# A change to a kernel

A Trainium2 kernel in raw Bass. Each change is traced through the code before it is run; then its result is given, and at the end why.

## The inputs

From the reference program:

~~~python
D_MODEL = 1024
BATCH = 1
SEQ = 256
DEPTH = 1
HEAD_DIM = D_MODEL // 8
DN_HEADS = 4
DN_DK = HEAD_DIM
DN_DV = HEAD_DIM
DN_CONV = 4
DN_CHUNK = 64
FOX_HEADS = 4
FOX_HD = HEAD_DIM
FOX_BLOCK = 128
MOE_EXPERTS = 32
MOE_TOPK = 4
MOE_FF = D_MODEL
MOE_BLOCK = 128
SWIGLU_LIMIT = 7.0
SWIGLU_ALPHA = 1.702
N_MOD = 6
RMS_EPS = 1e-6
L2_EPS = 1e-6
DN_QKV = DN_HEADS * (2 * DN_DK + DN_DV)
DN_W = DN_HEADS * DN_DV
FOX_W = FOX_HEADS * FOX_HD
IN_SIZES = (DN_QKV, DN_W, DN_HEADS, DN_HEADS, 3 * FOX_W, FOX_HEADS, D_MODEL, D_MODEL)
N_IN = sum(IN_SIZES)
kernel_name = "hybrid_deltanet_fox_moe_adaln"
_drawn_inputs = setup_inputs
def setup_inputs(seed: int = 0) -> dict:
    key = jax.random.key(seed)
    ks = jax.random.split(key, 24)
    f32 = jnp.float32
    nrm = jax.random.normal
    x = nrm(ks[0], (BATCH, SEQ, D_MODEL), f32)
    c = nrm(ks[1], (BATCH, D_MODEL), f32)
    w_ada = nrm(ks[2], (DEPTH, D_MODEL, N_MOD * D_MODEL), f32) * (0.5 * D_MODEL ** -0.5)
    b_ada = 0.02 * nrm(ks[3], (DEPTH, N_MOD * D_MODEL), f32)
    g_norm1 = 1.0 + 0.02 * nrm(ks[4], (DEPTH, D_MODEL), f32)
    w_in = nrm(ks[5], (DEPTH, D_MODEL, N_IN), f32) * D_MODEL ** -0.5
    conv_w = nrm(ks[6], (DEPTH, DN_CONV, DN_QKV), f32) * DN_CONV ** -0.5
    a_log = jnp.log(jax.random.uniform(ks[7], (DEPTH, DN_HEADS), f32, 1.0, 16.0))
    dt = jnp.exp(jax.random.uniform(ks[8], (DEPTH, DN_HEADS), f32, math.log(1e-3), math.log(1e-1)))
    dt_bias = jnp.log(jnp.expm1(dt))
    g_onorm = 1.0 + 0.02 * nrm(ks[9], (DEPTH, DN_DV), f32)
    b_fgate = jax.random.uniform(ks[10], (DEPTH, FOX_HEADS), f32, 1.0, 4.0)
    w_o_delta = nrm(ks[11], (DEPTH, DN_W, D_MODEL), f32) * DN_W ** -0.5
    w_o_fox = nrm(ks[12], (DEPTH, FOX_W, D_MODEL), f32) * FOX_W ** -0.5
    w_out = nrm(ks[13], (DEPTH, D_MODEL, D_MODEL), f32) * D_MODEL ** -0.5
    g_norm2 = 1.0 + 0.02 * nrm(ks[14], (DEPTH, D_MODEL), f32)
    w_router = nrm(ks[15], (DEPTH, D_MODEL, MOE_EXPERTS), f32) * D_MODEL ** -0.5
    b_router = 0.01 * nrm(ks[16], (DEPTH, MOE_EXPERTS), f32)
    w_gate_up = nrm(ks[17], (DEPTH, MOE_EXPERTS, D_MODEL, 2 * MOE_FF), f32) * D_MODEL ** -0.5
    b_gate_up = 0.01 * nrm(ks[18], (DEPTH, MOE_EXPERTS, 2 * MOE_FF), f32)
    w_down = nrm(ks[19], (DEPTH, MOE_EXPERTS, MOE_FF, D_MODEL), f32) * MOE_FF ** -0.5
    b_down = 0.01 * nrm(ks[20], (DEPTH, MOE_EXPERTS, D_MODEL), f32)
    g_final = 1.0 + 0.02 * nrm(ks[21], (D_MODEL,), f32)
    return {"x": x, "c": c, "w_ada": w_ada, "b_ada": b_ada, "g_norm1": g_norm1, "w_in": w_in,
            "conv_w": conv_w, "a_log": a_log, "dt_bias": dt_bias, "g_onorm": g_onorm, "b_fgate": b_fgate,
            "w_o_delta": w_o_delta, "w_o_fox": w_o_fox, "w_out": w_out, "g_norm2": g_norm2,
            "w_router": w_router, "b_router": b_router, "w_gate_up": w_gate_up, "b_gate_up": b_gate_up,
            "w_down": w_down, "b_down": b_down, "g_final": g_final}
def setup_inputs(seed=0):
    import zlib
    import numpy as np
    out = dict(_drawn_inputs(seed))
    spreads = {}
    factors = {'g_norm1': 2.874,
     'g_onorm': 4.882,
     'b_gate_up': 55.644,
     'b_down': 64.0,
     'g_final': 7.412,
     'g_norm2': 6.842,
     'b_router': 7.585}
    for name, (base, spread) in spreads.items():
        noise = np.random.default_rng([zlib.crc32(name.encode()), seed]).standard_normal(out[name].shape)
        drawn = base * np.exp(spread * noise) if base else spread * noise
        out[name] = __import__('jax').numpy.asarray(drawn.astype(out[name].dtype))
    for name, factor in factors.items():
        out[name] = (out[name] * factor).astype(out[name].dtype)
    return out
~~~

## The kernel

This version passes the check below. Parts that the changes do not touch are left out, as marked.

~~~python
from contextlib import ExitStack
import concourse.bass as bass
from concourse import mybir
F32 = mybir.dt.float32
U32 = mybir.dt.uint32
ALU = mybir.AluOpType
ACT = mybir.ActivationFunctionType
AX = mybir.AxisListType
P = 128
BIG = 1e30
def mask_columns():
    kept = [("ident", P), ("iota_slot", 64), ("iota_expert", 32), ("rms_eps", 1), ("ones", P), ("before", P)]
# ... lines 13 to 23 left out
def layer_kernel(nc, x, c, w_ada, b_ada, g_norm1, w_in, conv_w, a_log, dt_bias, g_onorm, b_fgate,
                 w_o_delta, w_o_fox, w_out, g_norm2, w_router, b_router, w_gate_up, b_gate_up,
                 w_down, b_down, g_final, kept_masks, early_masks, out):
    T, D = x.shape[1], x.shape[2]
    KD = D // P
    TT = T // P
    HD = g_onorm.shape[1]
    H = a_log.shape[1]
    CH = 64
# ... lines 33 to 38 left out
    SCALE = float(HD) ** -0.5
# ... lines 40 to 42 left out
    NSTREAM = 8
    LEVELS = 6
# ... lines 45 to 52 left out
    with ExitStack() as ctx:
# ... lines 54 to 56 left out
        ps = ctx.enter_context(nc.psum_tensor("ps", [P, 8, 512], F32))
        sems = {}
        def S(name):
            if name not in sems:
                sems[name] = ctx.enter_context(nc.semaphore(name))
            return sems[name]
# ... lines 63 to 82 left out
        mod = keep(o + 128, 48)
# ... lines 84 to 91 left out
        merged = keep(4096, 2048).rearrange("p (k n) -> p k n", k=KD)
# ... lines 93 to 97 left out
        fox_p0 = keep(0, 512).rearrange("p (h n) -> p h n", h=H)
        fox_p1 = keep(512, 1024).rearrange("p (h n) -> p h n", h=H)
        fox_e0 = keep(2048, 512).rearrange("p (h n) -> p h n", h=H)
        fox_e1 = keep(2560, 1024).rearrange("p (h n) -> p h n", h=H)
        fox_pt0 = keep(2048, 1024).rearrange("p (h n) -> p h n", h=H)
        fox_pt1 = keep(3072, 512).rearrange("p (h n) -> p h n", h=H)
        gates = arena(0, 4096).rearrange("p (m n) -> p m n", n=T)
# ... lines 105 to 108 left out
        qn, kn, vT = qkv[:, 0:4, :], qkv[:, 4:8, :], qkv[:, 8:12, :]
        fqk = arena(11300, 2048).rearrange("p (m n) -> p m n", n=T)
        fv = arena(13348, 1024).rearrange("p (t n) -> p t n", t=TT)
# ... lines 112 to 116 left out
        attn_t = arena(21412, 1024).rearrange("p (t h n) -> p t h n", t=TT, h=H)
# ... lines 118 to 121 left out
        Xm = arena(16292, 1024).rearrange("p (t h n) -> p t h n", t=TT, h=H)
# ... lines 123 to 125 left out
        u_sb = dec_l
        w_t = dec_a
        state = Lm[:, 0]
        vnew = Mm
        o_sb = Rm
        exg = keep(o + 1193, 1024).rearrange("p (h n) -> p h n", h=H)
        oaT = arena(12324, 1024).rearrange("p (h n) -> p h n", h=H)
        obT = arena(11300, 1024).rearrange("p (h n) -> p h n", h=H)
# ... lines 134 to 139 left out
        ident = km("ident")
# ... lines 141 to 153 left out
        eg = sm(16).rearrange("p (h n) -> p h n", h=H)
        A1, A2 = sm(8), sm(8)
        fmax, fsum = sm(8).rearrange("p (t h) -> p t h", t=TT), sm(8).rearrange("p (t h) -> p t h", t=TT)
# ... lines 157 to 173 left out
        def vec(name, i=0, n=1):
            return vecs[:, BCVEC[name] + i:BCVEC[name] + i + n]
# ... lines 176 to 182 left out
        def wait_past_first(eng, sem, count):
            if not (isinstance(count, int) and count == 0):
                eng.wait_ge(sem, count)
        def bank(b, a=0, n=512):
            return ps[:, b, a:a + n]
# ... lines 188 to 191 left out
            return win3[:, :, col:col + 256], ("p (k n) -> p k n", dict(k=KD))
        def rows_unit(w, r0, kk):
            return (w[0, r0:r0 + kk * P, :].rearrange("(k p) n -> p k n", p=P), ("p (k n) -> p k n", dict(k=kk)))
        UNITS = [("ada0", k, ada_unit(0, k)) for k in range(KD)]
        UNITS += [("dn", u, win_unit(256 * u)) for u in range(6)]
        UNITS += [("fqk", u, win_unit(COL_FOX + 256 * u)) for u in range(4)]
        UNITS += [("fv", u, win_unit(COL_FOX + 2 * W + 256 * u)) for u in range(2)]
        UNITS += [("z", u, win_unit(COL_Z + 256 * u)) for u in range(2)]
# ... lines 200 to 207 stand in the diff
        def unit_sb(n):
            return ring[:, n % NSTREAM, :]
        def unit_arrived(pe, name, i):
            n = UNIT_AT[(name, i)]
            pe.wait_ge(S(f"slot_in{n % NSTREAM}"), 16 * (n // NSTREAM + 1))
            return unit_sb(n)
        STREAMED = [16 * len(range(k, NUNITS, NSTREAM)) for k in range(NSTREAM)] + [0] * 12
        def expert_chunk_sem(u):
# ... lines 216 to 218 left out
        def _(sp):
            def stream(n):
                _, _, (src, view) = UNITS[n]
                if n >= NSTREAM:
                    sp.wait_ge(S("unit_used"), n - NSTREAM + 1)
# ... lines 224 to 226 left out
                sp.dma_start(dst, src).then_inc(S(f"slot_in{n % NSTREAM}"), 16)
            stream(0)
            sp.dma_start(masks_kept, kept_masks).then_inc(S("small_in"), 16)
            sp.dma_start(vrows[0:8, :], c[0].rearrange("(k p) -> k p", p=P)).then_inc(S("small_in"), 16)
            sp.dma_start(vrows[8:56, :], b_ada[0].rearrange("(k p) -> k p", p=P)).then_inc(S("small_in"), 16)
            sp.dma_start(vrows[56:64, :], g_norm1[0].rearrange("(k p) -> k p", p=P)).then_inc(S("small_in"), 16)
            sp.dma_start(vrows[64:72, :], g_norm2[0].rearrange("(k p) -> k p", p=P)).then_inc(S("small_in"), 16)
            sp.dma_start(vrows[72:120, :], conv_w[0].rearrange("j (k p) -> (j k) p", p=P)).then_inc(S("small_in"), 16)
            sp.dma_start(vrows[120:121, :], g_onorm).then_inc(S("small_in"), 16)
            sp.dma_start(xtok, x[0].rearrange("(t p) d -> p t d", p=P)).then_inc(S("x_in"), 16)
            for n in range(1, NUNITS):
                stream(n)
            def load_gu(e, par, k):
                sp.dma_start(ring[:, par * KD + k, :], w_gate_up[0, e, k * P:(k + 1) * P, :]).then_inc(
                    expert_chunk_sem(par * KD + k), 16)
            def load_dn(e, j):
                sp.dma_start(ring[:, 16 + j, :].rearrange("p (k n) -> p k n", k=2),
                             w_down[0, e, j * 256:(j + 1) * 256, :].rearrange("(k p) n -> p k n", p=P)).then_inc(
                    expert_chunk_sem(16 + j), 16)
# ... lines 246 to 254 stand in the diff
                load_gu(1, 1, k)
            sp.wait_ge(S("out_ps"), 4)
            for k in (2, 3, 4, 5):
                load_gu(0, 0, k)
            for k in range(4, KD):
                load_gu(1, 1, k)
            def next_gu(I, i, par, ks=range(KD)):
                for k in ks:
                    sp.wait_ge(S("gu_used"), I * 16 + (par * KD - 16 + k + 1))
                    load_gu(i * 2 + par, par, k)
            def next_dn(I, i, par):
                for j in range(4):
                    sp.wait_ge(S("dn_used"), I * 8 + (par * 4 - 4 + j + 1))
# ... lines 268 to 289 left out
            sp.wait_ge(S("gu_used"), n * (16 * PAIRS) + (16 * PAIRS - 8))
            sp.dma_start(flat[:, 0:1024], g_final.partition_broadcast(P)).then_inc(S("gfin_in"), 16)
        @block.tensor
        def _(pe):
            def mm(dst, lhsT, rhs, start, stop):
                return pe.matmul(dst, lhsT, rhs, start=start, stop=stop, skip_group_check=True)
            pe.wait_ge(S("small_in"), 112)
            pe.transpose(bank(7, 0, 121), vrows[0:121, :], ident[0:121, 0:121]).then_inc(S("vecs_t"), 1)
# ... lines 298 to 303 left out
            def ada(part, b, ks=range(KD)):
                for k in ks:
                    w = unit_arrived(pe, f"ada{part}", k)
                    for q in range(4):
                        last = mm(ps[32 * q:32 * q + 32, b, :], cb[:, k, :], w[:, 512 * q:512 * q + 512],
                                  k == 0, k == KD - 1)
                    last.then_inc(S("unit_used"), 1)
            def mod_transposes(part, b):
                pe.wait_ge(S("mod_rows_sb"), part + 1)
                for s in range(4):
                    last = pe.transpose(bank(b, s * P, P), mod_rows[:, s * P:(s + 1) * P], ident)
                last.then_inc(S("mod_cols_ps"), 1)
            pe.wait_ge(S("cb_ready"), 1)
            ada(0, 4, range(5))
            pe.wait_ge(S("xsq_ready"), 1)
            for k in range(KD):
                last = mm(bank(5, 0, T), km("ones"), tmp.rearrange("p (k n) -> p k n", k=KD)[:, k, :],
                          k == 0, k == KD - 1)
            last.then_inc(S("xss_ps"), 1)
            ada(0, 4, range(5, KD))
# ... lines 324 to 344 stand in the diff
            for k in range(KD):
                last = mm(ps[0:12, 2, 0:T], wsmall[:, k, :], hT[:, k, :], k == 0, k == KD - 1)
            last.then_inc(S("small_ps"), 1)
            project("fqk", 0)
            pe.wait_ge(S("small_t_ready"), 1)
            for t in range(TT):
                last = pe.transpose(bank(2, 256 + 12 * t, 12), small_t[0:12, t * P:(t + 1) * P], ident[0:12, 0:12])
            last.then_inc(S("small_ps"), 1)
            project("fqk", 1)
# ... lines 354 to 405 left out
            for t in range(TT):
                for h in range(H):
                    last = mm(bank(3 + t, h * P, P), kn[:, h, t * P:(t + 1) * P], qn[:, h, t * P:(t + 1) * P],
# ... lines 409 to 411 left out
            ada(1, 5)
            mod_transposes(1, 6)
            pe.wait_ge(S("X1_ready"), 1)
            for t in range(TT):
                for h in range(H):
                    last = pe.transpose(bank((2, 7)[t], h * P, P), Xm[:, t, h, :], ident)
            last.then_inc(S("U1_ps"), 1)
            project("gates", 0)
            pe.wait_ge(S("mod_cols_taken"), 2)
            pe.wait_ge(S("attn_ready"), 1)
# ... lines 422 to 443 stand in the diff
            last.then_inc(S("uw_ps"), 1)
            for t in range(TT):
# ... lines 446 to 516 stand in the diff
                for m in (2 * g, 2 * g + 1):
                    for k in range(KD):
                        last = mm(bank((5, 6, 7, 4)[g], (m % 2) * T, T), wo[k // 2][:, k % 2, m * P:(m + 1) * P],
                                  merged[:, k, :], k == 0, k == KD - 1)
                last.then_inc(S("out_ps"), 1)
            for k in range(KD):
                if k % 2 == 0:
                    pe.wait_ge(S("xsq_ready"), k // 2 + 2)
                last = mm(bank(5, 0, T), km("ones"), x1sq[:, k, :], k == 0, k == KD - 1)
            last.then_inc(S("xss_ps"), 1)
            pe.wait_ge(S("gt2b_ready"), 1)
            for k in range(KD):
                last = mm(bank(6 + k // 4, (k % 4) * P, P), gt2b[:, k, :], ident, True, True)
# ... lines 530 to 663 left out
        def _(act):
            chain = [0]
            def link(ins):
                chain[0] += 1
                ins.then_inc(S("act_chain"), 1)
                act.wait_ge(S("act_chain"), chain[0])
# ... lines 670 to 684 left out
            A(rstd, rstd, ACT.Exp, scale=-0.5).then_inc(S("rstd_ready"), 1)
# ... lines 686 to 689 left out
            nproj = [0]
            def take(name, u):
                n = nproj[0]
                nproj[0] += 1
                act.wait_ge(S("unit_used"), UNIT_AT[(name, u)] + 1)
                src = bank(n % 2).rearrange("p (m n) -> p m n", m=2)
                f = {"z": ACT.Silu, "gates": ACT.Sigmoid}.get(name, ACT.Copy)
                if name == "fv":
                    dst = fv[:, :, 256 * u:256 * u + 256]
                elif name == "dn":
                    dst = raw[:, 2 * u:2 * u + 2, 3:RAW]
                else:
                    dst = {"fqk": fqk, "z": zT, "gates": gates}[name][:, 2 * u:2 * u + 2, :]
                A(dst, src, f).then_inc(S("proj_taken"), 1)
# ... lines 704 to 709 left out
            A(small_t[0:12, :], ps[0:12, 2, 0:T], ACT.Copy).then_inc(S("small_t_ready"), 1)
# ... lines 711 to 720 left out
            A(e8, ab8, ACT.Exp, scale=-1.0).then_inc(S("e8_ready"), 1)
# ... lines 722 to 732 left out
            A(eg, exg[:, :, CH - 1:T:CH], ACT.Copy).then_inc(S("exg_ready"), 1)
            for half in range(2):
# ... lines 735 to 737 left out
                A(dst[:, 512:1024], bank(7), ACT.Ln, bias=km("rms_eps")).then_inc(S("qk_ss_taken"), 1)
                act.wait_ge(S("qk_ss_taken"), half + 1)
                A(dst, dst, ACT.Exp, scale=-0.5).then_inc(S("qk_rstd"), 1)
                take("fv", half)
            act.wait_ge(S("cums_taken"), 1)
            link(A(bx, cums[:, 0, :, 0:H], ACT.Exp))
            A(kdf, cums[:, 1, :, 0:H], ACT.Exp).then_inc(S("bx_ready"), 1)
            act.wait_ge(S("dec_ready"), 1)
            A(dec_l, dec_l, ACT.Exp, scale=-1.0)
            A(dec_a, dec_a, ACT.Exp).then_inc(S("decay_ready"), 1)
            take("z", 0)
            take("z", 1)
            take("gates", 0)
            for s in range(1, LEVELS):
# ... lines 752 to 780 stand in the diff
                    last = A(u_sb[:, t, h, :], bank(3 + t, h * P, P), ACT.Square,
                             accum_out=oss[:, t, h:h + 1])
            link(last)
            link(A(oss, oss, ACT.Ln, scale=1.0 / HD, bias=km("rms_eps")))
            A(oss, oss, ACT.Exp, scale=-0.5).then_inc(S("oss_ready"), 1)
            for g in range(4):
                act.wait_ge(S("x1_ready"), g + 1)
                A(x1sq[:, 2 * g:2 * g + 2, :], xT[:, 2 * g:2 * g + 2, :], ACT.Square).then_inc(S("xsq_ready"), 1)
            act.wait_ge(S("xss_ps"), 2)
            link(A(rs2, bank(5, 0, T), ACT.Ln, scale=1.0 / D, bias=km("rms_eps")))
            A(rs2, rs2, ACT.Exp, scale=-0.5).then_inc(S("rstd_ready"), 1)
            act.wait_ge(S("h2_scaled"), 1)
            for k in range(4):
                last = A(merged[:, k, :], merged[:, k, :], ACT.Identity, scale=A2[:, k:k + 1],
                         bias=mod[:, 24 + k:25 + k])
            last.then_inc(S("h2T_low"), 1)
            act.wait_ge(S("gt2_ps"), 1)
            A(gt2_row.rearrange("p (b n) -> p b n", b=2), ps[:, 6:8, :], ACT.Copy).then_inc(S("gt2_taken"), 1)
            act.wait_ge(S("logits_ps"), 1)
            A(small_t[0:E, :], ps[0:E, 5, 0:T], ACT.Copy).then_inc(S("logits_t_ready"), 1)
            for t in range(TT):
                act.wait_ge(S("h2tok_ps"), t + 1)
                A(h2tok[:, t, :].rearrange("p (b n) -> p b n", b=2), ps[:, 6:8, :], ACT.Copy).then_inc(
                    S("h2tok_taken"), 1)
            act.wait_ge(S("top_ready"), 1)
            for t in range(TT):
                last = A(top8[:, t, 0:TOPK], top8[:, t, 0:TOPK], ACT.Exp, bias=ssum[:, t:t + 1],
                         accum_out=ssum[:, 2 + t:3 + t])
            last.then_inc(S("top_exp"), 1)
            def take_xg(n):
                act.wait_ge(S("xg_ps"), n)
                A(xg[:, 0:4, :], bank(7).rearrange("p (k n) -> p k n", k=4), ACT.Copy).then_inc(S("xg_ready"), 1)
            def expert(i, par, more):
# ... lines 814 to 819 left out
                A(act_t, bank(7), ACT.Copy).then_inc(S("act_t_ready"), 1)
# ... lines 821 to 833 left out
            for t in range(TT):
# ... lines 835 to 838 left out
                link(A(x2sq[:, t, :].rearrange("p (b n) -> p b n", b=2), ps[:, 2 * t:2 * t + 2, :], ACT.Square,
                       accum_out=oss[:, 0, t:t + 1]))
                A(oss[:, 1, t:t + 1], oss[:, 0, t:t + 1], ACT.Sqrt, scale=1.0 / D, bias=km("rms_eps")).then_inc(
# ... lines 842 to 847 left out
        def _(dve):
            chain = [0]
            def link(ins):
                chain[0] += 1
                ins.then_inc(S("dve_chain"), 1)
                dve.wait_ge(S("dve_chain"), chain[0])
            TTn, TS, STT, CP = dve.tensor_tensor, dve.tensor_scalar, dve.scalar_tensor_tensor, dve.tensor_copy
# ... lines 855 to 857 left out
            CP(cb, vecs[:, 0:KD].unsqueeze(2).to_broadcast([P, KD, 32])).then_inc(S("cb_ready"), 1)
            dve.wait_ge(S("x_t"), 2)
            CP(xTf[:, 0:1024].rearrange("p (b n) -> p b n", b=2), ps[:, 0:2, :]).then_inc(S("xT_half"), 1)
# ... lines 861 to 864 left out
            def take_mod(part, b):
                dve.wait_ge(S("mod_cols_ps"), part + 1)
                m = mod[:, 16 * part:16 * part + 16].rearrange("p (i s) -> p i s", i=4)
                src = bank(b).rearrange("p (s i r) -> p i s r", s=4, i=4)[:, :, :, 0]
                bb = vec("b_ada", 16 * part, 16).rearrange("p (i s) -> p i s", i=4)
                ins = TTn(m, src, bb, ALU.add)
                ins.then_inc(S("mod_cols_taken"), 1)
                dve.wait_ge(S("mod_cols_taken"), part + 1)
            def take_mod_rows(part, b):
                dve.wait_ge(S("unit_used"), UNIT_AT[(f"ada{part}", KD - 1)] + 1)
                CP(mod_rows, bank(b)).then_inc(S("mod_rows_sb"), 1)
            take_mod_rows(0, 4)
            take_mod(0, 6)
            ins = STT(A1, mod[:, 8:16], 1.0, vec("g1", 0, KD), ALU.add, ALU.mult)
            ins.then_inc(S("A1_ready"), 1)
# ... lines 880 to 884 left out
            for u in range(6):
                dve.wait_ge(S("proj_taken"), u + 1)
# ... lines 887 to 898 left out
            ins = CP(s12, bank(2, 256, 24).rearrange("p (t c) -> p t c", t=TT))
            ins.then_inc(S("s12_ready"), 1)
# ... lines 901 to 905 left out
            STT(ab8, y8, -1.0, y8, ALU.mult, ALU.max).then_inc(S("y8_ready"), 1)
            dve.wait_ge(S("e8_ready"), 1)
            ins = TS(u8, e8, 1.0, None, ALU.add)
            ins.then_inc(S("u8_ready"), 1)
# ... lines 910 to 917 left out
            ins = TS(g8[:, :, 4:8], y8[:, :, 4:8], -1.0, None, ALU.mult)
            ins.then_inc(S("g8_ready"), 1)
            dve.wait_ge(S("g8_ready"), 1)
            CP(gb, g8.unsqueeze(3).to_broadcast([P, TT, 2 * H, P])).then_inc(S("gb_ready"), 1)
            dve.wait_ge(S("cums_ps"), 1)
            ins = CP(cums.rearrange("p a t h -> p (a t h)"), bank(2, 288, 48))
            ins.then_inc(S("cums_taken"), 1)
            dve.wait_ge(S("cums_taken"), 1)
            for half in range(2):
# ... lines 927 to 929 left out
                if half == 0:
                    STT(v, v, SCALE, r, ALU.mult, ALU.mult).then_inc(S("unit_qk"), 1)
                else:
                    TTn(v, v, r, ALU.mult).then_inc(S("unit_qk"), 1)
# ... lines 934 to 974 left out
            def level(s):
                for t in range(TT):
                    last = TTn(Mm[:, t], Lm[:, t], em(f"level{s}").unsqueeze(1).to_broadcast([P, H, P]), ALU.mult)
                return last
            link(level(0))
            for t in range(TT):
                last = TTn(Xm[:, t], ident.unsqueeze(1).to_broadcast([P, H, P]), Mm[:, t], ALU.subtract)
            last.then_inc(S("X1_ready"), 1)
            dve.wait_ge(S("X1_ready"), 1)
            level(1).then_inc(S("M_ready"), 1)
            dve.wait_ge(S("pairs_ps"), 2)
            for t in range(TT):
                last = TTn(attn_t[:, t], bank(3 + t).rearrange("p (h n) -> p h n", h=H), dec_a[:, t], ALU.mult)
            last.then_inc(S("attn_ready"), 1)
            TTn(qn, qn, exg, ALU.mult).then_inc(S("qd_ready"), 1)
            take_mod_rows(1, 5)
            take_mod(1, 6)
            dve.wait_ge(S("U1_ps"), 1)
# ... lines 993 to 1064 stand in the diff
                    last = STT(xT[:, m, :], bank((5, 6, 7, 4)[g], (m % 2) * T, T), mod[:, 16 + m:17 + m],
                               xT[:, m, :], ALU.mult, ALU.add)
                last.then_inc(S("x1_ready"), 1)
            dve.wait_ge(S("x1_ready"), 4)
            dve.wait_ge(S("rstd_ready"), 2)
            for half in range(2):
                ks = slice(4 * half, 4 * half + 4)
                ins = TTn(merged[:, ks, :], xT[:, ks, :], rs2.unsqueeze(1).to_broadcast([P, 4, T]), ALU.mult)
                ins.then_inc(S("h2_scaled"), 1)
            dve.wait_ge(S("h2_scaled"), 2)
            for k in range(4, KD):
                last = TS(merged[:, k, :], merged[:, k, :], A2[:, k:k + 1], mod[:, 24 + k:25 + k], ALU.mult, ALU.add)
# ... lines 1077 to 1084 left out
            TS(ssum[:, 0:2], top8[:, :, 0], -1.0, None, ALU.mult).then_inc(S("top_ready"), 1)
# ... lines 1086 to 1099 left out
            CP(counts, bank(4, 64, E)).then_inc(S("slots_taken"), 1)
            def weigh_choices():
# ... lines 1102 to 1105 left out
                for j in range(TOPK):
# ... lines 1107 to 1110 left out
                    ins = TTn(gate_w, gate_w, part, ALU.add)
                    if j == TOPK - 1:
                        ins.then_inc(S("gate_w_ready"), 1)
# ... lines 1114 to 1121 left out
                CP(rounds_u, rounds_f).then_inc(S("rounds_ready"), 1)
                dve.wait_ge(S("route_ps"), 2)
                CP(scat[0:E, :], ps[0:E, 7, 0:T]).then_inc(S("gates_t_ready"), 1)
                dve.wait_ge(S("gt2_taken"), 1)
                dve.wait_ge(S("bdown_in"), 16)
                TTn(ypair, ypair, gt2_row, ALU.mult).then_inc(S("bdown_ready"), 1)
# ... lines 1128 to 1138 left out
            def select(e, par):
                rows = ident.rearrange("p (q e) -> p q e", q=4)[:, :, bass.ds(e, 1)]
                return CP(sel[:, par], rows.to_broadcast([P, 4, SLOTS]))
            def take_xg(n):
                dve.wait_ge(S("xg_ps"), n)
                CP(xg[:, 4:8, :], bank(6).rearrange("p (k n) -> p k n", k=4)).then_inc(S("xg_ready"), 1)
            def expert(I, i, par, more):
# ... lines 1146 to 1148 left out
                TS(gate_a, bank(4), LIMIT, None, ALU.min).then_inc(S("gate_ready"), 1)
                TS(up_a, bank(5), LIMIT, -LIMIT, ALU.min, ALU.max).then_inc(S("up_ready"), 1)
                dve.wait_ge(S("gate_ready"), e + 1)
                dve.wait_ge(S("up_ready"), e + 1)
                STT(up_a, up_a, 1.0, gate_a, ALU.add, ALU.mult).then_inc(S("up_done"), 1)
                dve.wait_ge(S("up_done"), e + 1)
                dve.wait_ge(S("sig_ready"), e + 1)
                TTn(gate_a, up_a, sig_a, ALU.mult).then_inc(S("act_ready"), 1)
# ... lines 1157 to 1169 left out
                if par == 0:
                    dve.wait_ge(S("scat_ps"), I + 1)
                    CP(scat, bank(7, 0, T)).then_inc(S("scat_ready"), 1)
# ... lines 1173 to 1193 left out
            def later_round(q):
                dve.wait_ge(S("scattered"), q * PAIRS)
                TS(posm, posm, -float(SLOTS), None, ALU.add).then_inc(S("posm_moved"), 1)
# ... lines 1197 to 1260 left out
~~~

## The check

Each version is built for the chip and then run in the instruction-level simulator with its race detector on. The run must end, and the outputs must be finite and agree with the reference within bounds. A version can fail by a data race, a semaphore race, a deadlock, NaN or inf, wrong values, a read of memory that it has not written, or a refusal by the build. The simulator fills memory that was never written with NaN and refuses most reads of bytes that still belong to an earlier tile.

## Change 1, to the kernel above

~~~diff
--- before.py
+++ after.py
@@ -200,8 +200,8 @@
         UNITS += [("ada1", k, ada_unit(1, k)) for k in range(KD)]
         UNITS += [("gates", u, win_unit(COL_GATES + 256 * u)) for u in range(8)]
         UNITS += [("ada2", k, ada_unit(2, k)) for k in range(KD)]
+        UNITS += [("wo_fox", u, rows_unit(w_o_fox, 256 * u, 2)) for u in range(2)]
         UNITS += [("wo_delta", u, rows_unit(w_o_delta, 256 * u, 2)) for u in range(2)]
-        UNITS += [("wo_fox", u, rows_unit(w_o_fox, 256 * u, 2)) for u in range(2)]
         UNITS += [("w_out", u, rows_unit(w_out, 256 * u, 2)) for u in range(4)]
         NUNITS = len(UNITS)
         UNIT_AT = {(name, i): n for n, (name, i, _) in enumerate(UNITS)}
@@ -246,9 +246,12 @@
             sp.wait_ge(S("oT_ps"), 1)
             for j in range(4):
                 load_dn(0, j)
-            assert UNIT_AT[("wo_delta", 0)] % NSTREAM == 6 and NUNITS % NSTREAM == 6
-            sp.wait_ge(S("y_ps"), 8)
-            for k in (6, 7, 0, 1):
+            assert UNIT_AT[("wo_fox", 0)] % NSTREAM == 6 and NUNITS % NSTREAM == 6
+            sp.wait_ge(S("yb_ps"), 4)
+            for k in (6, 7):
+                load_gu(0, 0, k)
+            sp.wait_ge(S("ya_ps"), 4)
+            for k in (0, 1):
                 load_gu(0, 0, k)
             sp.wait_ge(S("merged_ready"), 4)
             for k in range(4):
@@ -324,21 +327,22 @@
             mod_transposes(0, 6)
             pe.wait_ge(S("hT_ready"), 2)
             nproj = [0]
-            def project(name, u):
+            def project(name, u, ms=(0, 1)):
                 n = nproj[0]
-                nproj[0] += 1
                 b = n % 2
                 w = unit_arrived(pe, name, u).rearrange("p (k n) -> p k n", k=KD)
-                if n >= 2:
+                if ms[0] == 0 and n >= 2:
                     pe.wait_ge(S("proj_taken"), n - 1)
-                for m in range(2):
+                for m in ms:
                     for k in range(KD):
                         if name == "fv":
                             lhsT, rhs = hT[:, k, m * P:(m + 1) * P], w[:, k, :]
                         else:
                             lhsT, rhs = w[:, k, m * P:(m + 1) * P], hT[:, k, :]
                         last = mm(bank(b, m * T, T), lhsT, rhs, k == 0, k == KD - 1)
-                last.then_inc(S("unit_used"), 1)
+                if ms[-1] == 1:
+                    last.then_inc(S("unit_used"), 1)
+                    nproj[0] += 1
             for u in range(6):
                 project("dn", u)
             pe.wait_ge(S("narrow_in"), 112)
@@ -422,22 +426,48 @@
             for s in range(1, LEVELS):
                 pe.wait_ge(S("U_ready"), s)
                 pe.wait_ge(S("M_ready"), s)
+                if s in (2, 3):
+                    pe.wait_ge(S("fox_s_taken"), s - 1)
+                if s == 5:
+                    pe.wait_ge(S("fox_pt_ready"), 1)
                 for t in range(TT):
                     for h in range(H):
                         last = mm(bank((2, 7)[t], h * P, P), Mm[:, t, h, :], Um[:, t, h, :], True, True)
                 last.then_inc(S("R_ps"), 1)
-                project("gates", s)
+                project("gates", s, (0,))
                 pe.wait_ge(S("R_ready"), s)
+                if s > 1:
+                    pe.wait_ge(S("X_ready"), s - 1)
                 for t in range(TT):
                     for h in range(H):
                         last = mm(bank(5 + t, h * P, P), Xm[:, t, h, :], Rm[:, t, h, :], True, True)
+                last.then_inc(S("XR_ps"), 1)
                 if s < LEVELS - 1:
                     for t in range(TT):
                         for h in range(H):
                             last = mm(bank(3 + t, h * P, P), Rm[:, t, h, :], Xm[:, t, h, :], True, True)
-                last.then_inc(S("XMX_ps"), 1)
-            project("gates", LEVELS)
+                    last.then_inc(S("RX_ps"), 1)
+                if s == 1:
+                    for h in range(H):
+                        last = mm(bank((2, 7)[h // 2], (h % 2) * T, T), fqk[:, h, P:T], fqk[:, H + h, :], True, True)
+                    last.then_inc(S("fox_ps"), 1)
+                if s == 2:
+                    for h in range(H):
+                        last = mm(bank(2, h * P, P), fqk[:, h, 0:P], fqk[:, H + h, 0:P], True, True)
+                    last.then_inc(S("fox_ps"), 1)
+                if s == 4:
+                    pe.wait_ge(S("fox_p_ready"), 1)
+                    for h in range(H):
+                        pe.transpose(bank((2, 7)[h // 2], (h % 2) * T, P), fox_p0[:, h, :], ident)
+                        last = pe.transpose(bank((2, 7)[h // 2], (h % 2) * T + P, P), fox_p1[:, h, 0:P], ident)
+                    last.then_inc(S("fox_ps"), 1)
+                if s == 5:
+                    for h in range(H):
+                        last = pe.transpose(bank(2, h * P, P), fox_p1[:, h, P:T], ident)
+                    last.then_inc(S("fox_ps"), 1)
+                project("gates", s, (1,))
             pe.wait_ge(S("U_ready"), LEVELS)
+            pe.wait_ge(S("fox_pt_ready"), 2)
             for t in range(TT):
                 for h in range(H):
                     last = mm(bank((2, 7)[t], h * P, P), Um[:, t, h, :], vb[:, t, h, :], True, True)
@@ -446,71 +476,73 @@
                 for h in range(H):
                     last = mm(bank(3 + t, h * P, P), kbx[:, t, h, :], Um[:, t, h, :], True, True)
             last.then_inc(S("uw_ps"), 1)
-            project("gates", LEVELS + 1)
-            pe.wait_ge(S("proj_taken"), nproj[0])
             for h in range(H):
-                q, k = fqk[:, h, :], fqk[:, H + h, :]
-                mm(bank(5, h * P, P), q[:, 0:P], k[:, 0:P], True, True)
-                last = mm(bank((6, 0)[h // 2], (h % 2) * T, T), q[:, P:T], k, True, True)
+                b = 5 + h // 2
+                mm(bank(b, (h % 2) * T, T), fv[:, 0, h * P:(h + 1) * P], fox_pt0[:, h, :], True, False)
+                last = mm(bank(b, (h % 2) * T + P, P), fv[:, 1, h * P:(h + 1) * P], fox_pt1[:, h, :], False, True)
             last.then_inc(S("fox_ps"), 1)
             pe.wait_ge(S("uw_taken"), 1)
             pe.wait_ge(S("uw_taken"), 2)
             pe.wait_ge(S("qd_ready"), 1)
+            between_state = {1: lambda: project("gates", LEVELS, (1,)), 2: lambda: project("gates", LEVELS + 1, (1,)),
+                             3: lambda: ada(2, 6, range(3, 6))}
+            between_vnew = {0: lambda: project("gates", LEVELS, (0,)), 1: lambda: project("gates", LEVELS + 1, (0,)),
+                            2: lambda: ada(2, 6, range(3)), 3: lambda: ada(2, 6, range(6, KD))}
             for n in range(NCH):
                 t, r = n // 2, (n % 2) * CH
                 rows = slice(r, r + CH)
                 toks = slice(n * CH, (n + 1) * CH)
-                pe.wait_ge(S("state_ready"), n + 1)
-                for h in range(H):
-                    last = mm(ps[rows, 2, h * P:(h + 1) * P], w_t[:, t, h, rows], state[:, h, :], True, True)
-                last.then_inc(S("ws_ps"), 1)
-                for h in range(H):
-                    mm(ps[rows, 3 + t, h * P:(h + 1) * P], qn[:, h, toks], state[:, h, :], h == 0, False)
+                if n > 0:
+                    pe.wait_ge(S("state_ready"), n)
+                    for h in range(H):
+                        last = mm(ps[rows, 2, h * P:(h + 1) * P], w_t[:, t, h, rows], state[:, h, :], True, True)
+                    last.then_inc(S("ws_ps"), 1)
+                    for h in range(H):
+                        mm(ps[rows, 3 + t, h * P:(h + 1) * P], qn[:, h, toks], state[:, h, :], h == 0, False)
+                    between_state[n]()
                 pe.wait_ge(S("vnew_ready"), n + 1)
                 if n < NCH - 1:
                     for h in range(H):
                         last = mm(bank(7, h * P, P), kd[rows, t, h, :], vnew[rows, t, h, :], True, True)
                     last.then_inc(S("ds_ps"), 1)
-                if n % 2:
+                if n == 0:
                     for h in range(H):
-                        last = mm(bank(3 + t, h * P, P), attn_t[:, t, h, :], vnew[:, t, h, :], False, True)
+                        mm(ps[rows, 3, h * P:(h + 1) * P], attn_t[rows, t, h, rows], vnew[rows, t, h, :], h == 0, True)
+                elif n % 2:
+                    cols = rows if n == 1 else slice(0, P)
+                    for h in range(H):
+                        last = mm(ps[cols, 3 + t, h * P:(h + 1) * P], attn_t[:, t, h, cols], vnew[:, t, h, :],
+                                  False, True)
                     last.then_inc(S("o_ps"), 1)
-                if n == 0:
-                    pe.wait_ge(S("fox_p_ready"), 1)
+                if n == 2:
+                    pe.wait_ge(S("obT_ready"), 1)
+                between_vnew[n]()
+            wf = [unit_arrived(pe, "wo_fox", u).rearrange("p (k n) -> p k n", k=2) for u in range(2)]
+            def out_branch(w, o, b, g, sem):
+                for m in (2 * g, 2 * g + 1):
+                    for k in range(H):
+                        last = mm(bank(b, (m % 2) * T, T), w[k // 2][:, k % 2, m * P:(m + 1) * P], o[:, k, :],
+                                  k == 0, k == H - 1)
+                last.then_inc(S(sem), 1)
+            pe.wait_ge(S("proj_taken"), nproj[0])
+            for g in range(4):
+                if g >= 2:
+                    pe.wait_ge(S("yb_taken"), g - 1)
+                out_branch(wf, obT, g % 2, g, "yb_ps")
+                if g == 0:
+                    mod_transposes(2, 6)
+                if g == 1:
+                    pe.wait_ge(S("on_ready"), 1)
                     for h in range(H):
-                        pe.transpose(bank((6, 0)[h // 2], (h % 2) * T, P), fox_p0[:, h, :], ident)
-                        pe.transpose(bank((6, 0)[h // 2], (h % 2) * T + P, P), fox_p1[:, h, 0:P], ident)
-                        last = pe.transpose(bank(5, h * P, P), fox_p1[:, h, P:T], ident)
-                    last.then_inc(S("fox_ps"), 1)
-                if n == 1:
-                    pe.wait_ge(S("fox_pt_ready"), 2)
-                    for h in range(H):
-                        b = (1, 5)[h // 2]
-                        mm(bank(b, (h % 2) * T, T), fv[:, 0, h * P:(h + 1) * P], fox_pt0[:, h, :], True, False)
-                        last = mm(bank(b, (h % 2) * T + P, P), fv[:, 1, h * P:(h + 1) * P], fox_pt1[:, h, :],
-                                  False, True)
-                    last.then_inc(S("fox_ps"), 1)
-            pe.wait_ge(S("on_ready"), 1)
-            for h in range(H):
-                for t in range(TT):
-                    last = pe.transpose(bank((2, 7)[h // 2], (h % 2) * T + t * P, P), o_sb[:, t, h, :], ident)
-            last.then_inc(S("oT_ps"), 1)
-            ada(2, 6)
-            mod_transposes(2, 0)
-            pe.wait_ge(S("obT_ready"), 1)
+                        for t in range(TT):
+                            last = pe.transpose(bank((2, 7)[h // 2], (h % 2) * T + t * P, P), o_sb[:, t, h, :], ident)
+                    last.then_inc(S("oT_ps"), 1)
+            wd = [unit_arrived(pe, "wo_delta", u).rearrange("p (k n) -> p k n", k=2) for u in range(2)]
             pe.wait_ge(S("oaT_ready"), 1)
-            wd = [unit_arrived(pe, "wo_delta", u).rearrange("p (k n) -> p k n", k=2) for u in range(2)]
-            wf = [unit_arrived(pe, "wo_fox", u).rearrange("p (k n) -> p k n", k=2) for u in range(2)]
             for g in range(4):
-                for br, (w, o) in enumerate(((wd, oaT), (wf, obT))):
-                    b = ((1, 2), (3, 4))[g % 2][br]
-                    if g >= 2:
-                        pe.wait_ge(S("y_taken"), 2 * (g - 2) + br + 1)
-                    for m in (2 * g, 2 * g + 1):
-                        for k in range(H):
-                            last = mm(bank(b, (m % 2) * T, T), w[k // 2][:, k % 2, m * P:(m + 1) * P], o[:, k, :],
-                                      k == 0, k == H - 1)
-                    last.then_inc(S("y_ps"), 1)
+                if g >= 2:
+                    pe.wait_ge(S("ya_taken"), g - 1)
+                out_branch(wd, oaT, 3 + g % 2, g, "ya_ps")
             wo = [unit_arrived(pe, "w_out", u).rearrange("p (k n) -> p k n", k=2) for u in range(4)]
             pe.wait_ge(S("merged_ready"), 4)
             for g in range(4):
@@ -752,29 +784,31 @@
                 act.wait_ge(S("R_ps"), s)
                 A(Rm[:, 0], bank(2).rearrange("p (h n) -> p h n", h=H), ACT.Copy)
                 A(Rm[:, 1], bank(7).rearrange("p (h n) -> p h n", h=H), ACT.Copy).then_inc(S("R_ready"), 1)
+                if s == 3:
+                    act.wait_ge(S("fox_max_ready"), 1)
+                    for t in range(TT):
+                        for h in range(H):
+                            p = (fox_p0, fox_p1)[t][:, h, :]
+                            last = A(p, p, ACT.Exp, bias=fmax[:, t, h:h + 1], accum_out=fsum[:, t, h:h + 1])
+                    last.then_inc(S("fox_exp"), 1)
+                if s == 4:
+                    act.wait_ge(S("fox_ps"), 3)
+                    A(fox_pt0[:, 0:2, :], ps[:, 2, :].rearrange("p (h n) -> p h n", h=2), ACT.Copy)
+                    A(fox_pt0[:, 2:4, :], ps[:, 7, :].rearrange("p (h n) -> p h n", h=2), ACT.Copy).then_inc(
+                        S("fox_pt_ready"), 1)
+                if s == 5:
+                    act.wait_ge(S("fox_ps"), 4)
+                    A(fox_pt1, bank(2).rearrange("p (h n) -> p h n", h=H), ACT.Copy).then_inc(S("fox_pt_ready"), 1)
                 take("gates", s)
-            take("gates", LEVELS)
             act.wait_ge(S("uw_ps"), 1)
             A(u_sb[:, 0], bank(2).rearrange("p (h n) -> p h n", h=H), ACT.Copy)
             A(u_sb[:, 1], bank(7).rearrange("p (h n) -> p h n", h=H), ACT.Copy).then_inc(S("uw_taken"), 1)
             act.wait_ge(S("uw_ps"), 2)
             A(w_t, ps[:, 3:5, :].rearrange("p t (h n) -> p t h n", h=H), ACT.Copy).then_inc(S("uw_taken"), 1)
+            act.wait_ge(S("fox_ps"), 5)
+            A(obT, ps[:, 5:7, :].rearrange("p b (h n) -> p (b h) n", h=2), ACT.Copy).then_inc(S("obT_ready"), 1)
+            take("gates", LEVELS)
             take("gates", LEVELS + 1)
-            for t in range(TT):
-                act.wait_ge(S("fox_max_ready"), t + 1)
-                for h in range(H):
-                    p = (fox_p0, fox_p1)[t][:, h, :]
-                    last = A(p, p, ACT.Exp, bias=fmax[:, t, h:h + 1], accum_out=fsum[:, t, h:h + 1])
-                last.then_inc(S("fox_exp"), 1)
-            act.wait_ge(S("fox_ps"), 2)
-            act.wait_ge(S("fox_s_taken"), 1)
-            A(fox_pt0[:, 0:2, :], ps[:, 6, :].rearrange("p (h n) -> p h n", h=2), ACT.Copy)
-            A(fox_pt0[:, 2:4, :], ps[:, 0, :].rearrange("p (h n) -> p h n", h=2), ACT.Copy).then_inc(
-                S("fox_pt_ready"), 1)
-            A(fox_pt1, bank(5).rearrange("p (h n) -> p h n", h=H), ACT.Copy).then_inc(S("fox_pt_ready"), 1)
-            act.wait_ge(S("fox_ps"), 3)
-            A(obT[:, 0:2, :], ps[:, 1, :].rearrange("p (h n) -> p h n", h=2), ACT.Copy)
-            A(obT[:, 2:4, :], ps[:, 5, :].rearrange("p (h n) -> p h n", h=2), ACT.Copy).then_inc(S("obT_ready"), 1)
             for t in range(TT):
                 act.wait_ge(S("o_ps"), t + 1)
                 for h in range(H):
@@ -993,72 +1027,89 @@
             CP(Um[:, 0], bank(2).rearrange("p (h n) -> p h n", h=H))
             CP(Um[:, 1], bank(7).rearrange("p (h n) -> p h n", h=H)).then_inc(S("U_ready"), 1)
             for s in range(1, LEVELS):
-                dve.wait_ge(S("XMX_ps"), s)
                 if s < LEVELS - 1:
-                    TTn(Xm, Xm, ps[:, 3:5, :].rearrange("p t (h n) -> p t h n", h=H), ALU.subtract)
+                    dve.wait_ge(S("R_ps"), s)
+                    level(s + 1).then_inc(S("M_ready"), 1)
+                dve.wait_ge(S("XR_ps"), s)
                 TTn(Um, Um, ps[:, 5:7, :].rearrange("p t (h n) -> p t h n", h=H), ALU.subtract).then_inc(
                     S("U_ready"), 1)
+                if s < LEVELS - 1:
+                    dve.wait_ge(S("RX_ps"), s)
+                    TTn(Xm, Xm, ps[:, 3:5, :].rearrange("p t (h n) -> p t h n", h=H), ALU.subtract).then_inc(
+                        S("X_ready"), 1)
+                    dve.wait_ge(S("X_ready"), s)
                 dve.wait_ge(S("U_ready"), s + 1)
-                if s < LEVELS - 1:
-                    level(s + 1).then_inc(S("M_ready"), 1)
+                if s == 1:
+                    dve.wait_ge(S("fox_ps"), 1)
+                    for j, b in enumerate((2, 7)):
+                        last = STT(fox_p1[:, 2 * j:2 * j + 2, :], bank(b).rearrange("p (h n) -> p h n", h=2), SCALE,
+                                   fox_e1[:, 2 * j:2 * j + 2, :], ALU.mult, ALU.subtract)
+                    last.then_inc(S("fox_s_taken"), 1)
+                if s == 2:
+                    dve.wait_ge(S("fox_ps"), 2)
+                    STT(fox_p0, bank(2).rearrange("p (h n) -> p h n", h=H), SCALE, fox_e0, ALU.mult,
+                        ALU.subtract).then_inc(S("fox_s_taken"), 1)
+                    dve.wait_ge(S("fox_s_taken"), 2)
+                    dve.tensor_reduce(fmax[:, 0, :], fox_p0, AX.X, ALU.max)
+                    link(dve.tensor_reduce(fmax[:, 1, :], fox_p1, AX.X, ALU.max))
+                    TS(fmax, fmax, -1.0, None, ALU.mult).then_inc(S("fox_max_ready"), 1)
+                if s == 3:
+                    dve.wait_ge(S("fox_exp"), 1)
+                    link(dve.reciprocal(fsum, fsum))
+                    TTn(fox_p0, fox_p0, fsum[:, 0, :].unsqueeze(2).to_broadcast([P, H, P]), ALU.mult)
+                    TTn(fox_p1, fox_p1, fsum[:, 1, :].unsqueeze(2).to_broadcast([P, H, T]), ALU.mult).then_inc(
+                        S("fox_p_ready"), 1)
             dve.wait_ge(S("M_ready"), LEVELS - 1)
-            dve.memset(state, 0.0).then_inc(S("state_ready"), 1)
-            dve.wait_ge(S("fox_ps"), 1)
-            STT(fox_p0, bank(5).rearrange("p (h n) -> p h n", h=H), SCALE, fox_e0, ALU.mult, ALU.subtract)
-            for j, b in enumerate((6, 0)):
-                last = STT(fox_p1[:, 2 * j:2 * j + 2, :], bank(b).rearrange("p (h n) -> p h n", h=2), SCALE,
-                           fox_e1[:, 2 * j:2 * j + 2, :], ALU.mult, ALU.subtract)
-            last.then_inc(S("fox_s_taken"), 1)
-            dve.wait_ge(S("fox_s_taken"), 1)
-            dve.tensor_reduce(fmax[:, 0, :], fox_p0, AX.X, ALU.max)
-            link(dve.tensor_reduce(fmax[:, 1, :], fox_p1, AX.X, ALU.max))
-            TS(fmax, fmax, -1.0, None, ALU.mult).then_inc(S("fox_max_ready"), 2)
+            dve.wait_ge(S("uw_ps"), 1)
+            CP(vnew[0:CH, 0], ps[0:CH, 2, :].rearrange("p (h n) -> p h n", h=H)).then_inc(S("vnew_ready"), 1)
             dve.wait_ge(S("uw_taken"), 1)
             for n in range(NCH):
                 t, r = n // 2, (n % 2) * CH
                 rows = slice(r, r + CH)
-                dve.wait_ge(S("ws_ps"), n + 1)
-                TTn(vnew[rows, t], u_sb[rows, t], ps[rows, 2, :].rearrange("p (h n) -> p h n", h=H),
-                    ALU.subtract).then_inc(S("vnew_ready"), 1)
+                if n > 0:
+                    dve.wait_ge(S("ws_ps"), n)
+                    TTn(vnew[rows, t], u_sb[rows, t], ps[rows, 2, :].rearrange("p (h n) -> p h n", h=H),
+                        ALU.subtract).then_inc(S("vnew_ready"), 1)
                 if n < NCH - 1:
                     dve.wait_ge(S("ds_ps"), n + 1)
-                    for h in range(H):
-                        last = STT(state[:, h, :], state[:, h, :], eg[:, h, n:n + 1], bank(7, h * P, P),
-                                   ALU.mult, ALU.add)
+                    if n == 0:
+                        last = CP(state, bank(7).rearrange("p (h n) -> p h n", h=H))
+                    else:
+                        for h in range(H):
+                            last = STT(state[:, h, :], state[:, h, :], eg[:, h, n:n + 1], bank(7, h * P, P),
+                                       ALU.mult, ALU.add)
                     last.then_inc(S("state_ready"), 1)
-                    dve.wait_ge(S("state_ready"), n + 2)
-                if n == 0:
-                    dve.wait_ge(S("fox_exp"), 2)
-                    link(dve.reciprocal(fsum, fsum))
-                    TTn(fox_p0, fox_p0, fsum[:, 0, :].unsqueeze(2).to_broadcast([P, H, P]), ALU.mult)
-                    TTn(fox_p1, fox_p1, fsum[:, 1, :].unsqueeze(2).to_broadcast([P, H, T]), ALU.mult).then_inc(
-                        S("fox_p_ready"), 1)
+                    dve.wait_ge(S("state_ready"), n + 1)
+            take_mod_rows(2, 6)
+            def take_yb(g):
+                dve.wait_ge(S("yb_ps"), g + 1)
+                gb_ms = gates[:, 8 + 2 * g:10 + 2 * g, :]
+                TTn(gb_ms, bank(g % 2).rearrange("p (m n) -> p m n", m=2), gb_ms, ALU.mult).then_inc(S("yb_taken"), 1)
+            take_yb(0)
+            take_mod(2, 6)
+            link(STT(A2, mod[:, 32:40], 1.0, vec("g2", 0, KD), ALU.add, ALU.mult))
             dve.wait_ge(S("oss_ready"), 1)
             for t in range(TT):
                 last = per_head(o_sb[:, t], 3 + t, oss[:, t, :])
             last.then_inc(S("on_ready"), 1)
+            take_yb(1)
             dve.wait_ge(S("oT_ps"), 1)
             for j, b in enumerate((2, 7)):
                 last = STT(oaT[:, 2 * j:2 * j + 2, :], bank(b).rearrange("p (h n) -> p h n", h=2), vec("go"),
                            zT[:, 2 * j:2 * j + 2, :], ALU.mult, ALU.mult)
             last.then_inc(S("oaT_ready"), 1)
-            take_mod_rows(2, 6)
-            take_mod(2, 0)
-            link(STT(A2, mod[:, 32:40], 1.0, vec("g2", 0, KD), ALU.add, ALU.mult))
-            dve.wait_ge(S("obT_ready"), 1)
+            take_yb(2)
+            take_yb(3)
             CP(gt2b, mod[:, 40:48].unsqueeze(2).to_broadcast([P, KD, P])).then_inc(S("gt2b_ready"), 1)
             for g in range(4):
-                ba, bb = ((1, 2), (3, 4))[g % 2]
                 ms = slice(2 * g, 2 * g + 2)
-                dve.wait_ge(S("y_ps"), 2 * g + 1)
-                TTn(merged[:, ms, :], bank(ba).rearrange("p (m n) -> p m n", m=2), gates[:, ms, :],
-                    ALU.mult).then_inc(S("y_taken"), 1)
-                dve.wait_ge(S("y_ps"), 2 * g + 2)
-                gb_ms = gates[:, 8 + 2 * g:10 + 2 * g, :]
-                ins = TTn(gb_ms, bank(bb).rearrange("p (m n) -> p m n", m=2), gb_ms, ALU.mult)
-                ins.then_inc(S("y_taken"), 1)
-                dve.wait_ge(S("y_taken"), 2 * g + 2)
-                TTn(merged[:, ms, :], merged[:, ms, :], gb_ms, ALU.add).then_inc(S("merged_ready"), 1)
+                dve.wait_ge(S("ya_ps"), g + 1)
+                TTn(merged[:, ms, :], bank(3 + g % 2).rearrange("p (m n) -> p m n", m=2), gates[:, ms, :],
+                    ALU.mult).then_inc(S("ya_taken"), 1)
+                dve.wait_ge(S("yb_taken"), g + 1)
+                dve.wait_ge(S("ya_taken"), g + 1)
+                TTn(merged[:, ms, :], merged[:, ms, :], gates[:, 8 + 2 * g:10 + 2 * g, :], ALU.add).then_inc(
+                    S("merged_ready"), 1)
             for g in range(4):
                 dve.wait_ge(S("out_ps"), g + 1)
                 for m in (2 * g, 2 * g + 1):
~~~

### Trace

1. Inventory, in diff order.
   - UNITS: wo_fox moves ahead of wo_delta in the ring.
   - SP: a new assert; slots 6,7 reload on `yb_ps`, slots 0,1 on `ya_ps`.
   - `project`: may run by halves (`ms`).
   - PE level loop: `XMX_ps` becomes `XR_ps` and `RX_ps`, `X_ready` is new, and fox work enters on banks 2 and 7.
   - PE tail: PV in banks 5,6; chunk 0 without state; projections and ada2 (bank 6) interleaved; the fox branch in banks 0,1 and the delta branch in 3,4.
   - ACT: fox exp and copies move into the levels; obT comes from banks 5,6.
   - DVE: `level(s+1)` starts earlier, fox work moves into s=1..3, a first `vnew` is copied from bank 2, state is copied from bank 7, and `take_yb` and the `ya` loop are new.

2. Ring. The counts are 8+6+4+2+2+8+8 = 38, ada2 to 46, wo_fox 46,47, wo_delta 48,49, w_out 50..53, so NUNITS = 54. 46%8 = 6 and 54%8 = 6, so the assert holds. wo_fox sits in slots 6,7 and wo_delta in 0,1. `yb_ps` 4 follows all wo_fox matmuls and `ya_ps` 4 all wo_delta ones, and matmuls complete in order. The last stream, n=53, needs `unit_used` 46, which is ada2's eighth unit and waits on no later DMA.

3. Split projection. gates s has n = 14+s and bank s%2. The first half waits `proj_taken` n-1: 14 at s=1, 16 at s=3, 20 for gates 7. ACT's takes of n=0..19 precede it in the last case. The second half's start flag clears bits, not data, and the first half is already complete. `nproj` and `unit_used` move once per unit, in UNITS order: gates 6 (n=0/1), gates 7 (n=1/2), ada2 3+3+2.

4. Levels, s=1. PE writes banks 2,7 and raises `R_ps` 1. DVE then overwrites Mm with `level(2)`. Is Mm still being read? `dve.wait_ge(S("R_ps"), s)` puts the write after its readers. PE waits `R_ready` 1, writes 5,6 (`XR_ps`) and 3,4 (`RX_ps`). DVE updates Um, then Xm after `RX_ps`, so after both Xm readers. At s=2, `U_ready` 2 protects banks 5,6 and `X_ready` 1 protects Xm and banks 3,4. At s=5 PE needs `X_ready` 4, raised at s=1..4; `M_ready` reaches 5.

5. Fox in the levels. Scores at s=1 go to banks 2,7 after `R_ready` 1, so after ACT's Rm copies. The R matmuls of s=2 wait `fox_s_taken` 1, those of s=3 wait 2. Max is made in DVE's s=2, exp in ACT's s=3, normalization in DVE's s=3, transposes in PE's s=4 and s=5 behind `fox_p_ready`. ACT drains 2,7 before s=5's R (`fox_pt_ready` 1), and bank 2 again before the U product (`fox_pt_ready` 2). fox_pt0 (2048..3071) and fox_pt1 (3072..3583) cover fox_e0 and fox_e1, whose readers finished at s=2. No wait cycle appears: each producer stands earlier in its own stream. The other users of keep(0,1536) and the location of the early masks are in omitted lines, so an overlay there cannot be judged.

6. PV and obT. Banks 5,6 are free after `U_ready` 6. obT at 11300..12323 covers the query half of fqk, last read before `fox_ps` 5. ada2 takes bank 6 only after `pe.wait_ge(S("obT_ready"), 1)` at n=2.

7. Chunk 0. State is zero, so vnew = u is right. `ps[rows, 3, ...]` with rows 0:64 gets start at h==0; the later heads find clear bits and overwrite. At n=1 the qn product clears only quadrants 2,3 of bank 3, and `cols = rows` makes the attention product touch 64:128 alone, with K=128. n=2 and n=3 seed both halves of bank 4 before the full-width accumulation. Values agree.
   Counts: PE waits `state_ready` 1,2,3 and DVE raises three; `ws_ps` reaches 3, `vnew_ready` 4, `ds_ps` 3.

8. The first vnew write is a new PSUM reader. PE writes the U·vb product to banks 2 and 7 and raises `uw_ps` 1. DVE runs
   `dve.wait_ge(S("uw_ps"), 1)` and `CP(vnew[0:CH, 0], ps[0:CH, 2, :]...)`, reading bank 2, partitions 0..63.
   ACT runs `act.wait_ge(S("uw_ps"), 1)` and `A(u_sb[:, 0], bank(2)...)`, reading bank 2, partitions 0..127.
   Is one ordered after the other? DVE's `dve.wait_ge(S("uw_taken"), 1)` stands after the CP, not before it. ACT waits on no `vnew_ready`. Could earlier ACT work keep them apart? `take("gates", 5)` depends on a projection issued before the U product; it gives no edge between the two reads. Both are released by the same increment and share bank 2, quadrants 0 and 1. The PSUM page of the Trainium skill counts ScalarE-read with VectorE-read of one bank and quadrant as a collision, with wrong data. The old code let DVE reach bank 2 only after `uw_taken` 1 and `ws_ps`. Nothing printed closes this one.

9. Other bank pairs near it. Bank 7: ACT's u_sb[:,1] read ends before `uw_taken` 1, which PE waits for before `ds` writes. Bank 2 at n=1: `state_ready` 1 follows both the CP and, through DVE's `uw_taken` wait, ACT's copy. Banks 3,4: ACT's w_t copy ends by `uw_taken` 2. These are ordered.

10. Output branches. PE waits `proj_taken` 22 before banks 0,1. g=0 leads to `yb_ps` 1, then `mod_transposes(2, 6)` behind `mod_rows_sb` 3. DVE runs mod_rows, yb(0), mod, `on_ready`, yb(1), oaT, yb(2), yb(3), matching PE's g=1 wait on `on_ready` and its `yb_taken` 1,2. Banks 3,4 are free after `on_ready`, which follows ACT's squares through `oss_ready`. The delta loop alternates 3,4 behind `ya_taken` 1,2. The merge waits both takens. `out_ps` banks 5,6,7,4 are drained before `merged_ready` 4. The removed DVE wait on `obT_ready` is covered through PE's wait and `yb_ps`. Each semaphore has one incrementing engine.

11. Weighing. Arithmetic, counts and waits for the rest close on printed lines, and no deadlock or missing write shows. The one open fault is step 8: unordered ACT and DVE reads of bank 2, quadrants 0,1, both started by `uw_ps` 1. Both are reads, so the remaining doubt is whether the check's detector reports a read against a read; by the chip's rule it is a bank conflict. The forecast is a PSUM bank conflict there, before any value is compared.

Verdict before the run: it fails with a data race (chance of passing: 39 in 100).

### Result

The version failed with a data race.

~~~text
PsumBankConflict: PSUM bank conflict (core 0): Activation READ(ps) and the earlier DVE READ(ps) both use PSUM bank 2, partitions 0-31, and nothing orders them: the earlier instruction is DVE instruction #154 and engine Activation is only synchronized with DVE instructions through #153.
Prior Instruction I-3850 : DVE TensorCopy wait:S[uw_ps]>=1 out=[dt.float32@ring_set+22528:[[40960, 64], [1, 512]]] in=[dt.float32@ps_set+1024:[[4096, 64], [1, 512]]]  update:S[vnew_ready]++1
Current Instruction I-3387 : ACT Activation wait:S[uw_ps]>=1 out=[dt.float32@ring_set+38820:[[40960, 128], [1, 512]]] in=[dt.float32@ps_set+1024:[[4096, 128], [1, 512]], 0, 1, 0] func=ActivationFunctionType.Copy 
~~~

## Trying a fix

Step 8 found this. The earlier instruction, #154, is DVE's copy into `vnew[0:CH, 0]`; the current one is ACT's copy into `u_sb[:, 0]`. Both wait only for `uw_ps` 1 and read bank 2. A repair must put ACT's read behind `vnew_ready` 1, which keeps the early vnew copy.

~~~diff
--- before.py
+++ after.py
@@ -802,6 +802,7 @@
                 take("gates", s)
             act.wait_ge(S("uw_ps"), 1)
-            A(u_sb[:, 0], bank(2).rearrange("p (h n) -> p h n", h=H), ACT.Copy)
-            A(u_sb[:, 1], bank(7).rearrange("p (h n) -> p h n", h=H), ACT.Copy).then_inc(S("uw_taken"), 1)
+            A(u_sb[:, 1], bank(7).rearrange("p (h n) -> p h n", h=H), ACT.Copy)
+            act.wait_ge(S("vnew_ready"), 1)
+            A(u_sb[:, 0], bank(2).rearrange("p (h n) -> p h n", h=H), ACT.Copy).then_inc(S("uw_taken"), 1)
             act.wait_ge(S("uw_ps"), 2)
             A(w_t, ps[:, 3:5, :].rearrange("p t (h n) -> p t h n", h=H), ACT.Copy).then_inc(S("uw_taken"), 1)
~~~

ACT copies bank 7 while DVE copies bank 2, then reads bank 2 behind `vnew_ready` 1. DVE raises that count before it waits for `uw_taken` 1, so no cycle arises. `uw_taken` still follows both ACT copies, and later `vnew_ready` increments follow the counted one on DVE. The remaining risk is a fault hidden behind this stop, above all the earlier fox writes over regions whose other users stand in left-out lines. Chance of passing: 82 in 100.

The patched version passed the check.

The run confirms that ordering ACT's bank-2 copy behind DVE's removes the conflict; the patched version was not run on a chip. The patch cures the fault and keeps the early `vnew` copy. It gives up overlap between the two bank-2 copies, and also holds back rows 64-127, which DVE's copy does not read. Moving `dve.wait_ge(S("uw_taken"), 1)` above the CP, in place of this patch, would also order the two reads, so "A repair must" is too strong; that move was not run, and it gives up the early `vnew` copy. Together with this patch it would deadlock, since each engine would wait for the other. The feared fault under the fox writes did not show.

## Why change 1 failed

The PSUM page of the Trainium skill gives the rule: ACT and DVE accesses that overlap in one bank and 32-partition quadrant collide, reads against reads included. Before the change, DVE's first bank-2 read in this stretch came only after `uw_taken` 1 and `ws_ps` 1.

A chip would be exposed too: the page reports `PSUM_COLLISION`, status 1004, and mostly wrong data for reads that overlap in time. This kernel on a chip was not run.

The trace in hindsight. The forecast was right, and step 8 decided it. The result settles step 11's doubt, "whether the check's detector reports a read against a read": it does.

One sentence in step 10 is false if taken for the whole kernel: "Each semaphore has one incrementing engine". Both ACT and DVE increment `xg_ready` in their `take_xg`. For the semaphores of the changed output branches it holds.

The recounted numbers agree: NUNITS 54, `proj_taken` 22, `fox_ps` 5, `M_ready` 5. Step 5 left the overlay at keep(0,1536) open on omitted lines. The patched version keeps the fox writes of the failing one and passes, so the check finds no fault there.

To carry over. When a change adds a second engine's read of a PSUM result, check whether one reader waits for the other, directly or through other engines, and compare their bank and 32-partition quadrants: two reads need an order, or separate quadrants, just as a write and a read do.
